# A change to a kernel

A Trainium2 kernel in raw Bass. Each change is traced through the code before it is run; then its result is given, and at the end why.

## The inputs

From the reference program:

~~~python
D_MODEL = 1024
BATCH = 1
SEQ = 256
DEPTH = 2
CHUNK = 64
N_MIXERS = 2
RMS_EPS = 1e-6
SWA_WINDOW = 128
SWA_CHUNKS = SWA_WINDOW // CHUNK
A_HEADS = 16
A_KV_HEADS = 4
A_GROUP = A_HEADS // A_KV_HEADS
A_HEAD_DIM = 64
A_Q_DIM = A_HEADS * A_HEAD_DIM
A_KV_DIM = A_KV_HEADS * A_HEAD_DIM
A_QKV_DIM = A_Q_DIM + 2 * A_KV_DIM
B_QK_HEADS = 8
B_V_HEADS = 16
B_HEAD_DIM = 128
B_QK_DIM = B_QK_HEADS * B_HEAD_DIM
B_V_DIM = B_V_HEADS * B_HEAD_DIM
B_CONV_DIM = 2 * B_QK_DIM + B_V_DIM
B_IN_DIM = B_CONV_DIM + B_V_DIM + 2 * B_V_HEADS
CONV_WIDTH = 4
D_FF_DENSE = 2816
N_EXPERTS = 8
TOP_K = 2
D_FF_EXPERT = 3584
kernel_name = 'hybrid_swa_sink_gdn_moe_trunk'
_drawn_inputs = setup_inputs
def setup_inputs(seed: int = 0) -> dict:
    key = jax.random.key(seed)
    ks = jax.random.split(key, 24)
    n_a = (DEPTH + 1) // 2
    n_b = DEPTH // 2
    f32 = jnp.float32
    def w(k, shape, fan_in):
        return jax.random.normal(k, shape, f32) * (fan_in ** -0.5)
    dt = jnp.exp(jax.random.uniform(ks[9], (n_b, B_V_HEADS), f32, np.log(1e-3), np.log(1e-1)))
    return {
        'x': jax.random.normal(ks[0], (BATCH, SEQ, D_MODEL), f32),
        'norm_g': 1.0 + 0.02 * jax.random.normal(ks[1], (DEPTH, 2, D_MODEL), f32),
        'final_norm_g': 1.0 + 0.02 * jax.random.normal(ks[2], (D_MODEL,), f32),
        'attn_w_qkv': w(ks[3], (n_a, D_MODEL, A_QKV_DIM), D_MODEL),
        'attn_b_qkv': 0.02 * jax.random.normal(ks[4], (n_a, A_QKV_DIM), f32),
        'attn_sinks': 0.5 * jax.random.normal(ks[5], (n_a, A_HEADS), f32),
        'attn_w_o': w(ks[6], (n_a, A_Q_DIM, D_MODEL), A_Q_DIM),
        'dn_w_in': w(ks[7], (n_b, D_MODEL, B_IN_DIM), D_MODEL),
        'dn_conv_w': w(ks[8], (n_b, CONV_WIDTH, B_CONV_DIM), CONV_WIDTH),
        'dn_a_log': jnp.log(jax.random.uniform(ks[10], (n_b, B_V_HEADS), f32, 1.0, 16.0)),
        'dn_dt_bias': dt + jnp.log(-jnp.expm1(-dt)),
        'dn_norm_g': 1.0 + 0.02 * jax.random.normal(ks[11], (n_b, B_HEAD_DIM), f32),
        'dn_w_o': w(ks[12], (n_b, B_V_DIM, D_MODEL), B_V_DIM),
        'ffn_w_gate': w(ks[13], (n_a, D_MODEL, D_FF_DENSE), D_MODEL),
        'ffn_w_up': w(ks[14], (n_a, D_MODEL, D_FF_DENSE), D_MODEL),
        'ffn_w_down': w(ks[15], (n_a, D_FF_DENSE, D_MODEL), D_FF_DENSE),
        'moe_w_router': w(ks[16], (n_b, D_MODEL, N_EXPERTS), D_MODEL),
        'moe_w_gate': w(ks[17], (n_b, N_EXPERTS, D_MODEL, D_FF_EXPERT), D_MODEL),
        'moe_w_up': w(ks[18], (n_b, N_EXPERTS, D_MODEL, D_FF_EXPERT), D_MODEL),
        'moe_w_down': w(ks[19], (n_b, N_EXPERTS, D_FF_EXPERT, D_MODEL), D_FF_EXPERT),
    }
def setup_inputs(seed=0):
    import zlib
    import numpy as np
    out = dict(_drawn_inputs(seed))
    spreads = {}
    factors = {}
    for name, (base, spread) in spreads.items():
        noise = np.random.default_rng([zlib.crc32(name.encode()), seed]).standard_normal(out[name].shape)
        drawn = base * np.exp(spread * noise) if base else spread * noise
        out[name] = jnp.asarray(drawn.astype(out[name].dtype))
    for name, factor in factors.items():
        out[name] = (out[name] * factor).astype(out[name].dtype)
    return out
~~~

## The kernel

This version passes the check below. Parts that the changes do not touch are left out, as marked.

~~~python
from contextlib import ExitStack
import numpy as np
import concourse.bass as bass
from concourse import mybir
ALU = mybir.AluOpType
ACT = mybir.ActivationFunctionType
F32 = mybir.dt.float32
F32R = mybir.dt.float32r
I32 = mybir.dt.int32
U32 = mybir.dt.uint32
AX_X = mybir.AxisListType.X
P = 128
SEQ = 256
TB = SEQ // P
D = 1024
KT = D // P
# ... lines 17 to 26 left out
GROUPS = 4
GH = VH // GROUPS
IN_DIM = 2 * QK_DIM + 2 * V_DIM + 2 * VH
NE = 8
FFE = 3584
ECH = 4
TURNS = 2 * NE
# ... lines 34 to 48 left out
    at, out = 0, []
# ... lines 50 to 61 left out
def trunk(nc, x, norm_g, final_norm_g, w_qkv, b_qkv, sinks, w_o, w_in, conv_w, a_log, dt_bias, dn_norm_g,
# ... lines 63 to 65 left out
    bank = [b[:, :] for b in psum]
    base = (nc.sbuf_base + 63) // 64 * 64
    KB = 1024
    def at(name, n, kb, dt=F32, parts=P):
        return nc.alloc_sbuf_tensor_at(name, [parts, n], dt, offset=base + int(kb * KB))
# ... lines 71 to 75 left out
    X = at("X", TB * D, 112)[:, :].rearrange("p (b d) -> p b d", b=TB)
# ... lines 77 to 114 left out
    h2hi = at("h2hi", TB * D, W0 + 0, F32R)[:, :].rearrange("p (b d) -> p b d", b=TB)
    h2lo = at("h2lo", TB * D, W0 + 8, F32R)[:, :].rearrange("p (b d) -> p b d", b=TB)
    sel = at("sel", TB * P, W0 + 20, F32R)[:, :].rearrange("p (b s) -> p b s", b=TB)
    selT = at("selT", TB * P, W0 + 21, F32R)
# ... lines 119 to 125 left out
    hTf = at("hTf", KT * SEQ, W0 + 34)[:, :].rearrange("p (k t) -> p k t", k=KT)
    gain3 = at("gain3", D, W0 + 42)
    H3 = at("H3", TB * D, W0 + 46)[:, :].rearrange("p (b d) -> p b d", b=TB)
    small_at = [0]
    def small(n):
        a = par[:, small_at[0]:small_at[0] + n]
        small_at[0] += n
        return a
    ms, rs = small(2), small(2)
    halfneg = small(8)
    sink8 = small(8)
    mx, nm, es, ssum, rsum = ([att[:, (w * NCH + n) * 8:(w * NCH + n + 1) * 8] for n in range(NCH)] for w in range(5))
    gcol = small(4 * KT)
    ba = small(TB * 2 * VH)
    sink16 = small(HEADS)
    convw = small(P)
    convw_v = convw.rearrange("p (w t) -> p w t", w=4)
    alog, dtb = small(VH), small(VH)
# ... lines 144 to 154 stand in the diff
    cwrow = at("cwrow", P, 131.875)
    grow = at("grow", P, 132.875, parts=4 * KT)
    def tb_(name):
        return tabs[:, TABLE[name]:TABLE[name] + P]
    ident = tb_("ident")
    with ExitStack() as ctx:
        def sem(name):
            if name not in sems:
                sems[name] = ctx.enter_context(nc.semaphore(name))
            return sems[name]
        landed = [sem(f"panel_landed{n}") for n in range(RAW)]
        hi_ready, lo_ready, panel_used = sem("hi_ready"), sem("lo_ready"), sem("panel_used")
        loads = sem("params_loaded")
        x_loaded, gain_loaded, tab_loaded = sem("x_loaded"), sem("gain_loaded"), sem("tab_loaded")
# ... lines 169 to 216 left out
        P_MOE = len(panels)
        EP = FFE // 256 * 3
        assert EP % RAW == 0 and EP % SPLIT == 0
        HEAD = 8
# ... lines 221 to 232 left out
        def last_turn(engine):
            again = engine.value_load(npass[0:1, 0:1], min_val=0, max_val=1)
            return again * NE + (NE - 1)
# ... lines 236 to 255 left out
        def _(sp):
            x_rows = x[0].rearrange("(b p) d -> p b d", p=P)
            sp.dma_start(ident, tab[:, 0:P]).then_inc(ident_loaded, 16)
            sp.dma_start(X[:, :, 0:D // 2], x_rows[:, :, 0:D // 2]).then_inc(x_loaded, 16)
            sp.dma_start(grow[:, :], norm_g.rearrange("l n (k p) -> (l n k) p", p=P)).then_inc(sem("rows_loaded"), 16)
            sp.dma_start(cwrow[:, :], conv_w[0].rearrange("w (t c) -> (w t) c", c=P)).then_inc(sem("rows_loaded"), 16)
            sp.dma_start(X[:, :, D // 2:], x_rows[:, :, D // 2:]).then_inc(x_late, 16)
            def panel(n, src, free):
                if free is not None:
                    sp.wait_ge(lo_ready, free)
                k = src.shape[1]
                sp.dma_start(slot(raw, n, RAW).rearrange("p (k n) -> p k n", k=k), src).then_inc(landed[n % RAW], 16)
# ... lines 268 to 271 left out
            sp.dma_start(bqkv[:, :], b_qkv.partition_broadcast(P)[:, 0]).then_inc(bias_loaded, 16)
            upto(3, RAW)
            sp.dma_start(abias, ali.rearrange("n p f -> p n f")).then_inc(bias_loaded, 16)
            sp.dma_start(sink16, sinks.partition_broadcast(P)[:, 0]).then_inc(bias_loaded, 16)
            upto(RAW, P_WO)
            sp.dma_start(tabs[:, P:], tab[:, P:]).then_inc(tab_loaded, 16)
            sp.dma_start(alog, a_log.partition_broadcast(P)[:, 0]).then_inc(loads, 16)
            sp.dma_start(dtb, dt_bias.partition_broadcast(P)[:, 0]).then_inc(loads, 16)
            sp.dma_start(wr.rearrange("p (k e) -> p k e", k=KT), w_router[0].rearrange("(k p) e -> p k e", p=P)).then_inc(loads, 16)
            upto(P_WO, P_FFN + 3)
            sp.wait_ge(sem("x_ready"), 2)
            sp.dma_start(wba[:, :].rearrange("p (k n) -> p k n", k=KT),
                         w_in[:, IN_DIM - 2 * VH:].rearrange("(k p) n -> p k n", p=P)).then_inc(phase_b_params, 16)
            sp.dma_start(ngain[:, :], dn_norm_g.partition_broadcast(P)[:, 0]).then_inc(phase_b_params, 16)
            upto(P_FFN + 3, P_MOE)
            sp.wait_ge(sem("o_done"), TB * GROUPS)
            sp.dma_start(gain3[:, :], norm_g[1, 1:2, :].partition_broadcast(P)[:, 0]).then_inc(gain_loaded, 16)
            def expert_panel(n, freed, src):
                sp.wait_ge(lo_ready, freed)
# ... lines 291 to 301 left out
            def body(e, it, following):
# ... lines 303 to 309 left out
                def down(c, at_):
                    for i in range(2 if c == ECH - 1 else 4):
                        r = c * 1024 + i * 256
                        panel_of(at_ + i, down_rows[bass.ds(e * FFE + r, 256), :].unsqueeze(0))
# ... lines 314 to 324 left out
            head()
            sp.wait_ge(sem("npass_ready"), 1)
            final = last_turn(sp)
            with sp.Fori(0, final) as it:
# ... lines 329 to 337 stand in the diff
        def _(pool):
            pool.memset(halfneg, -0.5).then_inc(sem("pool_const"), 1)
            pool.wait_ge(sem("pool_const"), 1)
            def rsqrt(dst, src, n, asked, count, scale):
                pool.wait_ge(sem(asked), count)
                pool.tensor_scalar(src, src, scale, EPS, ALU.mult, ALU.add).then_inc(sem("mean_ready"), 1)
                powers[0] += 1
                pool.wait_ge(sem("mean_ready"), powers[0])
                pool.tensor_tensor(dst, src, halfneg[:, 0:n], ALU.pow).then_inc(sem("rs_ready"), 1)
            powers = [0]
            def spread_g(g):
                for b in range(TB):
                    f_ = g32[:, b * VH + g * GH:b * VH + g * GH + GH].unsqueeze(2).broadcast_to([P, GH, P])
                    c_ = tb_("tri").unsqueeze(1).broadcast_to([P, GH, P])
                    i = pool.tensor_tensor(gm[:, 4 * b:4 * b + 4, :], c_, f_, ALU.mult)
                i.then_inc(sem("gm_ready"), 1)
            rsqrt(rs, ms, 2, "ms_ready", 1, 1.0 / D)
            for n in range(NCH - 1):
                s3 = sc[n][:, :].rearrange("p (j k) -> p j k", j=PAIRS)
                pool.wait_ge(sem("sums_ready"), n + 1)
                pool.tensor_tensor(s3, s3, rsum[n].unsqueeze(2).broadcast_to([P, PAIRS, P]), ALU.mult)\
                    .then_inc(sem("probs_ready"), 1)
            for m in range(1, 3):
                rsqrt(rs, ms, 2, "ms_ready", m + 1, 1.0 / D)
# ... lines 362 to 372 left out
            def off_diagonal(g, lv):
# ... lines 374 to 377 left out
                pool.tensor_tensor(o, A, m_, ALU.mult).then_inc(sem("off_ready"), 1)
            for g in range(GROUPS):
# ... lines 380 to 388 left out
                pool.tensor_tensor(E, E, tb_("tri").unsqueeze(1).broadcast_to([P, 8, P]), ALU.mult).then_inc(sem("masked"), 1)
# ... lines 390 to 409 left out
        def _(act):
            chain = [0]
            def link(i):
                chain[0] += 1
                i.then_inc(sem("act_chain"), 1)
                act.wait_ge(sem("act_chain"), chain[0])
            def hi(n, v):
# ... lines 417 to 419 left out
                act.copy(slot(whi, n, SPLIT), slot(raw, n, RAW)).then_inc(hi_ready, 1)
            hi_panels = Split(hi)
            def split_hi(norm):
                for j in range(4):
                    act.wait_ge(sem("hT_psum"), 4 * norm + j + 1)
# ... lines 425 to 428 left out
            def sum_squares():
                for b in range(TB):
                    i = act.activation(squares[:, b, :], X[:, b, :], ACT.Square, accum_out=ms[:, b:b + 1])
                i.then_inc(sem("ms_ready"), 1)
# ... lines 433 to 444 left out
            act.copy(vsh[HD:P, 1, :], qkv[0:HD, 1, QKV - 256:]).then_inc(sem("vsh_ready"), 1)
            hi_panels.upto(4)
            def heads_sb(f0, f1, step):
                for f in range(f0, f1, step):
                    act.wait_ge(sem("head_psum"), f + 1)
                    act.copy(head_dst(f), head_src(f)).then_inc(sem("head_sb"), 1)
# ... lines 451 to 489 left out
            act.wait_ge(sem("rs_ready"), 2)
            for c in range(FCH + 1):
                if c < FCH:
# ... lines 493 to 500 left out
                    act.copy(hhi[:, :], bank[2]).then_inc(sem("hhi_ready"), 1)
# ... lines 502 to 504 left out
            act.wait_ge(sem("rs_ready"), 3)
            act.wait_ge(phase_b_params, 32)
            act.copy(hhi[:, 0:256], wba[:, :]).then_inc(sem("wba_hi"), 1)
            act.wait_ge(loads, 48)
# ... lines 509 to 516 left out
            def gate_sums():
                act.wait_ge(sem("gsum_psum"), 1)
                act.activation(egc, bank[5][:, 0:32], ACT.Exp)
                act.copy(gc, bank[5][:, 0:32]).then_inc(sem("gate_act"), 1)
                act.wait_ge(sem("gate_dve"), 3)
                act.activation(etail, etail, ACT.Exp).then_inc(sem("gate_act"), 1)
# ... lines 523 to 529 left out
            def outputs_hi(g):
                for f in range(2):
                    act.wait_ge(sem("on_psum"), 2 * g + f + 1)
                    act.copy(onhi[:, f * 512:(f + 1) * 512], bank[f]).then_inc(sem("onhi_ready"), 1)
# ... lines 534 to 540 left out
            for g in range(GROUPS):
# ... lines 542 to 569 left out
                act.activation(E, E, ACT.Exp).then_inc(sem("decay_ready"), 1)
# ... lines 571 to 580 left out
                for lv in range(1, LEVELS):
                    u = g * (LEVELS - 1) + lv - 1
                    for b in range(TB):
                        act.wait_ge(sem("P_psum"), 2 * u + b + 1)
                        act.copy(Pm[:, 4 * b:4 * b + 4, :], four(2 + b)).then_inc(sem("P_ready"), 1)
                    if lv < LEVELS - 1:
                        v_ = g * (LEVELS - 2) + lv - 1
                        for b in range(TB):
                            act.wait_ge(sem("T_psum"), 2 * v_ + b + 1)
                            act.copy(T[:, 4 * b:4 * b + 4, :], four(b)).then_inc(sem("T_ready"), 1)
# ... lines 591 to 594 left out
                for b in range(TB):
                    i = act.copy(wT[:, 4 * b:4 * b + 4, :], four(4 + b))
                i.then_inc(sem("wT_ready"), 1)
                for b in range(TB):
                    act.wait_ge(sem("v_psum"), g * TB + b + 1)
                    act.copy(vnew, bank[2].rearrange("p (h d) -> p h d", h=GH)).then_inc(sem("v_ready"), 1)
                    act.wait_ge(sem("o_psum"), g * TB + b + 1)
                    for h in range(GH):
                        i = act.activation(osq[:, h * P:(h + 1) * P], bank[b][:, h * P:(h + 1) * P], ACT.Square,
                                           accum_out=ss8[:, 4 * b + h:4 * b + h + 1])
                    i.then_inc(sem("sq_ready"), 1)
                    if b == 0:
# ... lines 607 to 621 stand in the diff
                act.copy(slot(whi, n, SPLIT), slot(raw, n, RAW)).then_inc(hi_ready, 1)
            def silu(used, wide_):
                act.wait_ge(panel_used, used)
                for h in range(2 if wide_ else 1):
                    i = act.activation(esil[:, h * 512:(h + 1) * 512], bank[h], ACT.Silu)
                i.then_inc(sem("esil_ready"), 1)
            def hidden_hi(u, wide_):
                act.wait_ge(sem("ehT_psum"), u + 1)
                for h in range(2 if wide_ else 1):
                    i = act.copy(ehhi[:, h * 512:(h + 1) * 512], bank[6 + h])
                i.then_inc(sem("ehhi_ready"), 1)
            def picked_rows(done):
                for h in range(2):
                    act.wait_ge(sem("pick_psum"), done + (h + 1))
                    act.copy(picked[:, h * 512:(h + 1) * 512], bank[6 + h]).then_inc(sem("picked_ready"), 1)
            def gathered_hi(done):
                for h in range(2):
                    act.wait_ge(sem("gath_psum"), done + (h + 1))
                    act.copy(xhi[:, h * 512:(h + 1) * 512], bank[6 + h]).then_inc(sem("gxhi_ready"), 1)
            def output_hi(used):
                act.wait_ge(panel_used, used)
                for h in range(2):
                    i = act.copy(yhi[:, h * 512:(h + 1) * 512], bank[4 + h])
                i.then_inc(sem("yhi_ready"), 1)
            def body(it, last):
# ... lines 647 to 659 left out
                act.copy(selT[:, :], bank[6][:, 0:256]).then_inc(sem("selT_ready"), 1)
# ... lines 661 to 675 left out
                    return
                gathered_hi(it * 2 + 2)
                hi_upto(31, 35)
                hidden_hi(it * ECH + 3, False)
# ... lines 680 to 692 stand in the diff
            output_hi(final * EP + (P_MOE + EP))
        @block.vector
        def _(dve):
            chain = [0]
            def link(i):
                chain[0] += 1
                i.then_inc(sem("dve_chain"), 1)
                dve.wait_ge(sem("dve_chain"), chain[0])
            def lo(n, v):
                dve.wait_ge(hi_ready, v + 1)
                dve.tensor_tensor(slot(wlo, n, SPLIT), slot(raw, n, RAW), slot(whi, n, SPLIT).bitcast(F32),
                                  ALU.subtract).then_inc(lo_ready, 1)
            lo_panels = Split(lo)
            def norm(n, g_, h_):
                dve.wait_ge(gain_loaded, 16 * (n - 2))
                for b in range(TB):
                    i = dve.tensor_tensor_reduce(h_[:, b, :], X[:, b, :], X[:, b, :], 1.0, 0.0, ALU.mult, ALU.add,
                                                 ms[:, b:b + 1])
                i.then_inc(sem("ms_ready"), 1)
                dve.wait_ge(sem("rs_ready"), n + 1 + 3 * GROUPS)
                for b in range(TB):
                    i = dve.scalar_tensor_tensor(out=h_[:, b, :], in0=X[:, b, :], scalar=rs[:, b:b + 1], in1=g_,
                                                 op0=ALU.mult, op1=ALU.mult)
                i.then_inc(sem("h_ready"), 1)
            def split_lo(norm):
                for j in range(4):
                    dve.wait_ge(sem("xhi_ready"), 4 * norm + j + 1)
# ... lines 720 to 737 left out
            dve.tensor_copy(gcol, bank[4][:, 0:4 * KT]).then_inc(sem("gcol_ready"), 1)
            dve.wait_ge(sem("gcol_ready"), 1)
            split_lo(0)
            for c in range(3):
                lo_panels.upto(min(2 * c + 3, P_WO))
                dve.wait_ge(panel_used, 2 * c + 2)
                dve.wait_ge(sem("rs_ready"), 1)
# ... lines 745 to 759 left out
            def largest(n):
# ... lines 761 to 770 left out
                dve.tensor_tensor(es[n], sink8, mx[n], ALU.subtract).then_inc(sem("max_ready"), 1)
# ... lines 772 to 823 left out
            dve.tensor_tensor(hlo[:, 0:256], wba[:, :], hhi[:, 0:256].bitcast(F32), ALU.subtract).then_inc(sem("wba_lo"), 1)
            dve.wait_ge(sem("ba_psum"), 1)
            dve.wait_ge(sem("rs_ready"), 3)
            for b in range(TB):
                i = dve.tensor_scalar(ba[:, b * 32:(b + 1) * 32], bank[4][:, b * 32:(b + 1) * 32], rs[:, b:b + 1], None, ALU.mult)
# ... lines 829 to 833 left out
            twice = lambda t: t.unsqueeze(1).broadcast_to([P, TB, VH])
            dve.tensor_scalar(beta, beta, 1.0, None, ALU.add)
            link(dve.tensor_tensor(two(sa), a2, twice(dtb), ALU.add))
            dve.reciprocal(beta, beta)
            link(dve.tensor_scalar(sb_, sa, -1.0, None, ALU.mult))
            dve.tensor_tensor(sb_, sa, sb_, ALU.max).then_inc(sem("gate_dve"), 1)
            dve.wait_ge(sem("gate_act"), 2)
            link(dve.scalar_tensor_tensor(out=sb_, in0=sa, scalar=0.0, in1=sb_, op0=ALU.max, op1=ALU.add))
            dve.scalar_tensor_tensor(out=two(g32), in0=two(sb_), scalar=-1.0, in1=twice(alog),
                                     op0=ALU.mult, op1=ALU.mult).then_inc(sem("gate_dve"), 1)
            lo_panels.upto(P_IN + 4)
            dve.wait_ge(sem("gate_act"), 3)
            dve.scalar_tensor_tensor(out=ebeta, in0=beta, scalar=-1.0, in1=egc, op0=ALU.mult, op1=ALU.mult)
            dve.tensor_tensor(etail, bank[5][:, 32:64], gc, ALU.subtract).then_inc(sem("gate_dve"), 1)
# ... lines 848 to 853 stand in the diff
                for b in range(TB):
                    i = dve.tensor_scalar(group_part(g)[:, b, :], bank[6 + b], rs[:, b:b + 1], None, ALU.mult)
                i.then_inc(sem("z_scaled"), 1)
            def outputs_lo(g):
                for f in range(2):
                    dve.wait_ge(sem("onhi_ready"), 2 * g + f + 1)
                    s_ = slice(f * 512, (f + 1) * 512)
                    dve.tensor_tensor(onlo[:, s_], bank[f], onhi[:, s_].bitcast(F32), ALU.subtract).then_inc(sem("onlo_ready"), 1)
            def add_outputs(g, h, first_bank):
                dve.wait_ge(panel_used, WO[g, h] + 1)
                for b in range(TB):
                    s_ = X[:, b, h * 512:(h + 1) * 512]
                    i = dve.tensor_tensor(s_, s_, bank[first_bank(b, h)], ALU.add)
                return i
            def conv_taps(g, half):
                for w in (2, 1, 0):
                    s_ = 3 - w
                    for t in range(4 * half, 4 * half + 4):
                        if w == 2:
                            dve.wait_ge(sem("tap_ready"), 8 * g + t // 2 * 2 + 2)
                        i = dve.scalar_tensor_tensor(out=cvall[:, t, s_:], in0=conv_src(t)[:, 0:SEQ - s_],
                                                     scalar=tap(g, t, w), in1=cvall[:, t, s_:], op0=ALU.mult, op1=ALU.add)
                    if w:
                        link(i)
# ... lines 878 to 880 left out
            for g in range(GROUPS):
# ... lines 882 to 890 left out
                dve.tensor_reduce(ss8, qkT, AX_X, ALU.add).then_inc(sem("qk_sums"), 1)
# ... lines 892 to 899 left out
                dve.wait_ge(sem("rs_ready"), 3 + 3 * g + 1)
                r3 = r8.rearrange("p (b n) -> p b n", b=TB)
                link(dve.tensor_scalar(r3[:, :, 0:2], r3[:, :, 0:2], BH ** -0.5, None, ALU.mult))
                dve.tensor_tensor(qk, qk, r8.unsqueeze(2).broadcast_to([P, 8, P]), ALU.mult).then_inc(sem("qkn_ready"), 1)
# ... lines 904 to 937 left out
                for b in range(TB):
                    t_ = T[:, 4 * b:4 * b + 4, :]
                    dve.tensor_tensor(t_, eye, t_, ALU.subtract).then_inc(sem("T1_ready"), 1)
                ahead(2)
                for lv in range(1, LEVELS):
                    u = g * (LEVELS - 1) + lv - 1
                    for b in range(TB):
# ... lines 945 to 948 left out
                        dve.tensor_tensor(t_, t_, bank[4 + b].rearrange("p (n f) -> p n f", n=4), ALU.subtract)\
# ... lines 950 to 953 left out
                for b in range(TB):
# ... lines 955 to 957 left out
                    elif g + 1 < GROUPS:
                        z_scaled(g + 1)
                    dve.wait_ge(sem("rs_ready"), 3 + 3 * g + 2 + b)
                    o3 = otmp[b][:, :].rearrange("p (h d) -> p h d", h=GH)
                    link(dve.tensor_tensor(o3, bank[b].rearrange("p (h d) -> p h d", h=GH),
                                           r8[:, 4 * b:4 * b + 4].unsqueeze(2).broadcast_to([P, GH, BH]), ALU.mult))
                    z_ = group_part(g)[:, b, :]
                    dve.wait_ge(sem("zg_ready"), g + 1)
                    dve.tensor_tensor(z_, z_, otmp[b][:, :], ALU.mult).then_inc(sem("o_done"), 1)
                    if b == 0:
                        ahead(9)
            outputs_lo(GROUPS - 1)
            lo_panels.upto(P_MOE - 1)
# ... lines 971 to 1025 stand in the diff
                                  ALU.subtract).then_inc(lo_ready, 1)
            def hidden(u, used, wide_):
                dve.wait_ge(sem("esil_ready"), u + 1)
                dve.wait_ge(panel_used, used)
                for h in range(2 if wide_ else 1):
                    s_ = slice(h * 512, (h + 1) * 512)
                    i = dve.tensor_tensor(ehid[:, s_], bank[2 + h], esil[:, s_], ALU.mult)
                i.then_inc(sem("ehid_ready"), 1)
            def hidden_lo(u, wide_):
                dve.wait_ge(sem("ehhi_ready"), u + 1)
                for h in range(2 if wide_ else 1):
                    s_ = slice(h * 512, (h + 1) * 512)
                    i = dve.tensor_tensor(ehlo[:, s_], bank[6 + h], ehhi[:, s_].bitcast(F32), ALU.subtract)
                i.then_inc(sem("ehlo_ready"), 1)
            def select(turn):
                for b in range(TB):
                    i = dve.tensor_scalar(sel[:, b, :], tb_("iota"), pos[:, b, bass.ds(turn, 1)], None, ALU.is_equal)
                i.then_inc(sem("sel_ready"), 1)
            def gathered_lo(done):
                for h in range(2):
                    dve.wait_ge(sem("gxhi_ready"), done + (h + 1))
                    s_ = slice(h * 512, (h + 1) * 512)
                    dve.tensor_tensor(xlo[:, s_], bank[6 + h], xhi[:, s_].bitcast(F32), ALU.subtract)\
# ... lines 1049 to 1055 left out
            def add_output(it, weight, k):
                b, h = divmod(k, 2)
                dve.wait_ge(sem("comb_psum"), it * 4 + (k + 1))
                dve.wait_ge(sem("acc_added"), it * 4 + 1)
                s_ = X[:, b, h * 512:(h + 1) * 512]
                dve.scalar_tensor_tensor(out=s_, in0=bank[6 + k % 2], scalar=weight(b), in1=s_,
                                         op0=ALU.mult, op1=ALU.add).then_inc(sem("acc_added"), 1)
            def body(it, last):
# ... lines 1064 to 1084 left out
                if not last:
                    dve.wait_ge(sem("selT_ready"), it + 2)
# ... lines 1087 to 1095 left out
                    hidden_lo(it * ECH + 3, False)
                    return
                gathered_lo(it * 2 + 2)
                lo_upto(31, 35)
# ... lines 1100 to 1114 stand in the diff
            output_lo(final + 1)
            for k in range(4):
                add_output(final + 1, lambda b: cmb[:, b, NE:NE + 1], k)
            dve.wait_ge(sem("acc_added"), final * 4 + 9)
            norm(4, gain3[:, :], H3)
        @block.tensor
        def _(pe):
# ... lines 1122 to 1126 left out
            def xT(k, b):
                s_ = slice(k * SEQ + b * P, k * SEQ + (b + 1) * P)
# ... lines 1129 to 1131 left out
            def wide_panel(n, half, outs):
                use(n)
                for b in range(TB):
                    for k in range(4):
                        kt = half * 4 + k
                        i = triple(outs[b], *xT(kt, b), n, slice(k * 512, (k + 1) * 512), kt == 0, kt == KT - 1)
                i.then_inc(panel_used, 1)
                return n + 1
            def narrow_panel(n, outs):
                use(n)
                for b in range(TB):
                    for k in range(KT):
                        i = triple(outs[b], *xT(k, b), n, slice(k * 256, (k + 1) * 256), k == 0, k == KT - 1)
                i.then_inc(panel_used, 1)
                return n + 1
            def row_half(n, b, lhs, first, last):
                use(n)
                for k in range(2):
                    for h in range(2):
                        i = triple(bank[4 + 2 * b + h], *lhs(k, b), n, slice(k * 1024 + h * 512, k * 1024 + (h + 1) * 512),
# ... lines 1152 to 1155 left out
                    i = row_half(n, b, lhs, first, last)
                i.then_inc(panel_used, 1)
                return n + 1
            def transposed(h_, norm):
# ... lines 1160 to 1169 stand in the diff
                            i = pe.transpose(bank[j][:, kk * SEQ + b * P:kk * SEQ + (b + 1) * P],
                                             h_[:, b, k * P:(k + 1) * P], ident)
                    i.then_inc(sem("hT_psum"), 1)
            pe.wait_ge(ident_loaded, 16)
            pe.wait_ge(sem("rows_loaded"), 32)
            pe.transpose(bank[4][:, 0:4 * KT], grow[:, :], ident[0:4 * KT, 0:4 * KT])
            pe.transpose(bank[4][:, 4 * KT:4 * KT + P], cwrow[:, :], ident).then_inc(sem("rows_psum"), 1)
            transposed(X, 0)
# ... lines 1178 to 1474 left out
                            i = pe.matmul(o_, qdecT[:, m, :], S[:, h, :], start=False, stop=True)
                    i.then_inc(sem("o_psum"), 1)
            outputs_T(GROUPS - 1)
# ... lines 1478 to 1500 stand in the diff
                for j in range(first, end):
                    m, i = divmod(j, 4)
                    n = n0 + j
                    pe.wait_ge(lo_ready, done * EP + (n + 1))
                    for k in range(2):
                        kt = 2 * i + k
                        for h in range(2):
                            at_ = k * 1024 + h * 512
                            last = triple(bank[2 * m + h], *gxT(kt), n, slice(at_, at_ + 512), kt == 0, kt == KT - 1)
                    last.then_inc(panel_used, 1)
            def gate_up_half(n0, done, first, end):
                for j in range(first, end):
# ... lines 1513 to 1515 left out
                    for k in range(4):
                        kt = 4 * i + k
                        last = triple(bank[2 * m], *gxT(kt), n, slice(k * 512, (k + 1) * 512), kt == 0, kt == KT - 1)
                    last.then_inc(panel_used, 1)
            def down(n0, done, u, m0, m1, first, last):
                pe.wait_ge(sem("ehlo_ready"), u + 1)
                for m in range(m0, m1):
                    n = n0 + m
                    pe.wait_ge(lo_ready, done * EP + (n + 1))
                    for k in range(2):
                        s_ = slice((2 * m + k) * P, (2 * m + k + 1) * P)
# ... lines 1527 to 1555 left out
            def body(it, last):
# ... lines 1557 to 1559 left out
                pe.wait_ge(sem("selT_ready"), it + 1)
# ... lines 1561 to 1564 left out
                for k in (2, 3):
                    pe.wait_ge(sem("acc_added"), it * 4 + k)
                    scatter(k)
                down(B_MOE + D0, it, it * ECH, 0, 3, True, False)
                pe.wait_ge(sem("acc_added"), it * 4 + 4)
# ... lines 1570 to 1573 left out
                pe.wait_ge(sem("selT_ready"), it + 2)
                pe.wait_ge(sem("acc_added"), it * 4 + 5)
# ... lines 1576 to 1591 left out
                    gate_up(B_MOE + GN, it, 0, 8)
                down(B_MOE + (D3_LAST if last else D3), it, it * ECH + 3, 0, 2, False, True)
            pe.wait_ge(sem("zeroed"), 1)
            pick(0)
# ... lines 1596 to 1601 stand in the diff
            pe.wait_ge(sem("ylo_ready"), final + 2)
            pe.wait_ge(sem("ehlo_ready"), final * ECH + ECH)
            for k in range(4):
                if k >= 2:
                    pe.wait_ge(sem("acc_added"), final * 4 + (4 + k))
                scatter(k)
_INS = ["x", "norm_g", "final_norm_g", "attn_w_qkv", "attn_b_qkv", "attn_sinks", "attn_w_o", "dn_w_in", "dn_conv_w",
# ... lines 1609 to 1629 left out
~~~

## The check

Each version is built for the chip and then run in the instruction-level simulator with its race detector on. The run must end, and the outputs must be finite and agree with the reference within bounds. A version can fail by a data race, a semaphore race, a deadlock, NaN or inf, wrong values, a read of memory that it has not written, or a refusal by the build. The simulator fills memory that was never written with NaN and refuses most reads of bytes that still belong to an earlier tile.

## Change 1, to the kernel above

~~~diff
--- before.py
+++ after.py
@@ -144,11 +144,13 @@
     wr = small(KT * NE)
     g32, beta, gc, egc, ebeta, etail, sa, sb_ = (small(2 * VH) for _ in range(8))
     r8, ss8 = small(8), small(8)
-    lg, top, oh1, oh2, tmp8, msk = (small(TB * NE) for _ in range(6))
+    lg, top, oh1, oh2, tmp8 = (small(TB * NE) for _ in range(5))
     pos, cmb = (small(TB * (TURNS + 1)).rearrange("p (b e) -> p b e", b=TB) for _ in range(2))
     topi = small(TB * NE)
     gt, e2, cnt = small(4), small(4), small(1)
     assert small_at[0] <= 964
+    ranks = at("ranks", 6 * NE, 125.5)
+    own, earlier = ranks[:, 0:3 * NE], ranks[:, 3 * NE:6 * NE]
     wba = at("wba", KT * 2 * VH, W0 + 72.0 - 1)
     npass = at("npass", 1, 131.8125, I32)
     ngain = at("ngain", BH, W0 + 72)
@@ -329,9 +331,9 @@
                 e, following = sp.snap(it % NE), sp.snap((it + 1) % NE)
                 body(e, it, following)
             body(NE - 1, final, None)
+            sp.wait_ge(sem("h2_ready"), TB)
+            sp.dma_start(gain3[:, :], final_norm_g.rearrange("(a d) -> a d", a=1).partition_broadcast(P)[:, 0]).then_inc(gain_loaded, 16)
             sp.wait_ge(sem("h_ready"), 1)
-            sp.dma_start(gain3[:, :], final_norm_g.rearrange("(a d) -> a d", a=1).partition_broadcast(P)[:, 0]).then_inc(gain_loaded, 16)
-            sp.wait_ge(sem("h_ready"), 2)
             sp.dma_start(out[0].rearrange("(b p) d -> p b d", p=P), H3).then_inc(sem("out_stored"), 16)
             sp.wait_ge(sem("out_stored"), 16)
         @block.gpsimd
@@ -607,15 +609,12 @@
                         ahead(9)
             outputs_hi(GROUPS - 1)
             hi_panels.upto(P_MOE - 1)
-            act.wait_ge(sem("h_ready"), 1)
-            act.copy(h2hi, H3).then_inc(sem("h2hi_ready"), 1)
             for j in range(4):
                 act.wait_ge(sem("hT_psum"), 13 + j)
                 act.copy(hTf[:, 2 * j:2 * j + 2, :], bank[j].rearrange("p (k t) -> p k t", k=2)).then_inc(sem("hTf_ready"), 1)
-            act.wait_ge(sem("route_dve"), 1)
-            act.activation(e2[:, 0:2], e2[:, 0:2], ACT.Exp).then_inc(sem("route_act"), 1)
-            act.wait_ge(sem("npass_ready"), 1)
-            final = last_turn(act)
+            for b in range(TB):
+                act.wait_ge(sem("h2_ready"), b + 1)
+                act.copy(h2hi[:, b, :], H3[:, b, :]).then_inc(sem("h2hi_ready"), 1)
             def ehi(n, done):
                 act.wait_ge(landed[n % RAW], done * (16 * EP // RAW) + 16 * (n // RAW + 1))
                 act.wait_ge(panel_used, done * EP + (n - SPLIT + 1))
@@ -680,13 +679,18 @@
                 hi_upto(35, 39)
                 silu(used(UN), True)
                 hi_upto(39, EP)
-            act.wait_ge(sem("zeroed"), 1)
+            for i in range(3):
+                ehi(P_MOE + i, 0)
+            act.wait_ge(sem("route_dve"), 1)
+            act.activation(e2[:, 0:2], e2[:, 0:2], ACT.Exp).then_inc(sem("route_act"), 1)
             picked_rows(0)
             gathered_hi(0)
-            for i in range(7):
+            for i in range(3, 7):
                 ehi(P_MOE + i, 0)
             silu(P_MOE + 4, True)
             ehi(P_MOE + 7, 0)
+            act.wait_ge(sem("npass_ready"), 1)
+            final = last_turn(act)
             with act.Fori(0, final) as it:
                 body(it, False)
             body(final, True)
@@ -848,6 +852,10 @@
             dve.wait_ge(sem("gate_act"), 4)
             lo_panels.upto(P_IN + 6)
             dve.wait_ge(tab_loaded, 16)
+            dve.wait_ge(loads, 48)
+            w3 = wr.rearrange("p (k e) -> p k e", k=KT)
+            dve.tensor_tensor(w3, w3, gcol[:, 3 * KT:4 * KT].unsqueeze(2).broadcast_to([P, KT, NE]), ALU.mult)
+            dve.memset(ranks[:, :], 0.0).then_inc(sem("router_ready"), 1)
             def z_scaled(g):
                 dve.wait_ge(panel_used, PROJ[g, 5] + 1)
                 dve.wait_ge(sem("ch_psum"), 2 * g + 1)
@@ -971,55 +979,22 @@
             for h in range(2):
                 add_outputs(GROUPS - 1, h, lambda b, h: 4 + 2 * b + h).then_inc(sem("x_ready"), 1)
             dve.wait_ge(sem("x_ready"), 6)
-            norm(3, gain3[:, :], H3)
-            dve.wait_ge(sem("h2hi_ready"), 1)
-            dve.tensor_tensor(h2lo, H3, h2hi.bitcast(F32), ALU.subtract).then_inc(sem("h2lo_ready"), 1)
-            dve.wait_ge(sem("logit_psum"), 1)
-            link(dve.tensor_copy(lg, bank[4][:, 0:TB * NE]))
-            topu = topi.bitcast(U32)
             for b in range(TB):
-                i = dve.max(top[:, b * NE:(b + 1) * NE], lg[:, b * NE:(b + 1) * NE])
-            link(i)
+                i = dve.tensor_tensor_reduce(H3[:, b, :], X[:, b, :], X[:, b, :], 1.0, 0.0, ALU.mult, ALU.add, ms[:, b:b + 1])
+            i.then_inc(sem("ms_ready"), 1)
+            dve.memset(selT[:, :].bitcast(F32), 0.0).then_inc(sem("selT_ready"), 1)
+            for h in range(2):
+                i = dve.memset(bank[4 + h], 0.0)
+            i.then_inc(sem("zeroed"), 1)
+            dve.wait_ge(gain_loaded, 16)
+            dve.wait_ge(sem("rs_ready"), 4 + 3 * GROUPS)
             for b in range(TB):
-                i = dve.max_index(topu[:, b * NE:(b + 1) * NE], top[:, b * NE:(b + 1) * NE], lg[:, b * NE:(b + 1) * NE])
-            link(i)
-            link(dve.tensor_copy(tmp8, topu))
-            t3 = top.rearrange("p (b e) -> p b e", b=TB)
-            i3 = tmp8.rearrange("p (b e) -> p b e", b=TB)
-            dve.tensor_tensor(e2[:, 0:2], t3[:, :, 1], t3[:, :, 0], ALU.subtract).then_inc(sem("route_dve"), 1)
+                dve.scalar_tensor_tensor(out=H3[:, b, :], in0=X[:, b, :], scalar=rs[:, b:b + 1], in1=gain3[:, :],
+                                         op0=ALU.mult, op1=ALU.mult).then_inc(sem("h2_ready"), 1)
             for b in range(TB):
-                dve.tensor_scalar(oh1[:, b * NE:(b + 1) * NE], tb_("iota")[:, 0:NE], i3[:, b, 0:1], None, ALU.is_equal)
-                i = dve.tensor_scalar(oh2[:, b * NE:(b + 1) * NE], tb_("iota")[:, 0:NE], i3[:, b, 1:2], None, ALU.is_equal)
-            link(i)
-            dve.tensor_tensor(msk, oh1, oh2, ALU.add).then_inc(sem("route_dve"), 1)
-            dve.wait_ge(sem("route_act"), 1)
-            link(dve.tensor_scalar(gt[:, 0:2], e2[:, 0:2], 1.0, None, ALU.add))
-            link(dve.reciprocal(gt[:, 0:2], gt[:, 0:2]))
-            link(dve.tensor_tensor(gt[:, 2:4], gt[:, 0:2], e2[:, 0:2], ALU.mult))
-            for b in range(TB):
-                s_ = slice(b * NE, (b + 1) * NE)
-                i = dve.tensor_scalar(cmb[:, b, 1:NE + 1], oh1[:, s_], gt[:, b:b + 1], None, ALU.mult)
-            link(i)
-            for b in range(TB):
-                s_ = slice(b * NE, (b + 1) * NE)
-                i = dve.scalar_tensor_tensor(out=cmb[:, b, 1:NE + 1], in0=oh2[:, s_], scalar=gt[:, 2 + b:3 + b], in1=cmb[:, b, 1:NE + 1],
-                                             op0=ALU.mult, op1=ALU.add)
-            link(i)
-            dve.tensor_copy(cmb[:, :, NE + 1:], cmb[:, :, 1:NE + 1])
-            dve.tensor_copy(cmb[:, :, 0:1], cmb[:, :, NE:NE + 1])
-            dve.wait_ge(sem("rank_psum"), 1)
-            by_block = lambda t: t.rearrange("p (b e) -> p b e", b=TB)
-            link(dve.tensor_tensor(pos[:, :, 0:NE], by_block(bank[5][:, 0:TB * NE]), by_block(msk), ALU.mult))
-            link(dve.tensor_scalar(pos[:, :, 0:NE], pos[:, :, 0:NE], -1.0, None, ALU.add))
-            dve.tensor_scalar(pos[:, :, NE:TURNS], pos[:, :, 0:NE], -float(P), None, ALU.add)
-            dve.tensor_scalar(pos[:, :, TURNS:], pos[:, :, 0:1], -float(2 * P), None, ALU.add)
-            link(dve.tensor_reduce(cnt, bank[5][:, 16:16 + NE], AX_X, ALU.max))
-            link(dve.tensor_scalar(cnt, cnt, float(P) + 0.5, 1.0, ALU.is_gt, ALU.mult))
-            link(dve.tensor_copy(npass[:, :], cnt))
-            dve.tensor_copy(gt[:, 0:1], gt[:, 0:1]).then_inc(sem("npass_ready"), 1)
-            dve.tensor_copy(gt[:, 1:2], gt[:, 1:2]).then_inc(sem("acc_added"), 1)
-            dve.wait_ge(sem("npass_ready"), 1)
-            final = last_turn(dve)
+                dve.wait_ge(sem("h2hi_ready"), b + 1)
+                i = dve.tensor_tensor(h2lo[:, b, :], H3[:, b, :], h2hi[:, b, :].bitcast(F32), ALU.subtract)
+            i.then_inc(sem("h2lo_ready"), 1)
             def elo(n, done):
                 dve.wait_ge(hi_ready, done * EP + (n + 1))
                 dve.tensor_tensor(slot(wlo, n, SPLIT), slot(raw, n, RAW), slot(whi, n, SPLIT).bitcast(F32),
@@ -1100,15 +1075,65 @@
                 hidden_lo(it * ECH + 3, False)
                 lo_upto(35, EP)
                 hidden(it * ECH + 4, used(D3), True)
-            dve.memset(selT[:, :].bitcast(F32), 0.0).then_inc(sem("selT_ready"), 1)
-            for h in range(2):
-                i = dve.memset(bank[4 + h], 0.0)
-            i.then_inc(sem("zeroed"), 1)
+            elo(P_MOE, 0)
+            dve.wait_ge(sem("logit_psum"), 1)
+            for b in range(TB):
+                i = dve.tensor_copy(lg[:, b * NE:(b + 1) * NE], bank[6 + b][:, 0:NE])
+            link(i)
+            topu = topi.bitcast(U32)
+            for b in range(TB):
+                i = dve.max(top[:, b * NE:(b + 1) * NE], lg[:, b * NE:(b + 1) * NE])
+            link(i)
+            for b in range(TB):
+                i = dve.max_index(topu[:, b * NE:(b + 1) * NE], top[:, b * NE:(b + 1) * NE], lg[:, b * NE:(b + 1) * NE])
+            link(i)
+            link(dve.tensor_copy(tmp8, topu))
+            t3 = top.rearrange("p (b e) -> p b e", b=TB)
+            i3 = tmp8.rearrange("p (b e) -> p b e", b=TB)
+            for b in range(TB):
+                dve.tensor_scalar(oh1[:, b * NE:(b + 1) * NE], tb_("iota")[:, 0:NE], i3[:, b, 0:1], None, ALU.is_equal)
+                i = dve.tensor_scalar(oh2[:, b * NE:(b + 1) * NE], tb_("iota")[:, 0:NE], i3[:, b, 1:2], None, ALU.is_equal)
+            link(i)
+            msk = own[:, 0:TB * NE]
+            dve.tensor_tensor(earlier[:, NE:2 * NE], oh1[:, 0:NE], oh2[:, 0:NE], ALU.add)
+            link(dve.tensor_tensor(msk, oh1, oh2, ALU.add))
+            dve.tensor_tensor(earlier[:, 2 * NE:], own[:, 0:NE], own[:, NE:2 * NE], ALU.add).then_inc(sem("masks_ready"), 1)
+            link(dve.tensor_tensor(e2[:, 0:2], t3[:, :, 1], t3[:, :, 0], ALU.subtract))
+            dve.tensor_tensor(e2[:, 0:2], e2[:, 0:2], rs, ALU.mult).then_inc(sem("route_dve"), 1)
+            dve.wait_ge(sem("rank_psum"), 1)
+            by_block = lambda t: t.rearrange("p (b e) -> p b e", b=TB)
+            dve.tensor_reduce(cnt, bank[0][:, 2 * NE:3 * NE], AX_X, ALU.max)
+            link(dve.tensor_tensor(pos[:, :, 0:NE], by_block(bank[0][:, 0:TB * NE]), by_block(msk), ALU.mult))
+            link(dve.tensor_scalar(pos[:, :, 0:NE], pos[:, :, 0:NE], -1.0, None, ALU.add))
             select(0)
+            dve.tensor_scalar(pos[:, :, NE:TURNS], pos[:, :, 0:NE], -float(P), None, ALU.add)
+            dve.tensor_scalar(pos[:, :, TURNS:], pos[:, :, 0:1], -float(2 * P), None, ALU.add)
+            link(dve.tensor_scalar(cnt, cnt, float(P) + 0.5, 1.0, ALU.is_gt, ALU.mult))
+            link(dve.tensor_copy(npass[:, :], cnt))
+            dve.tensor_copy(cnt, cnt).then_inc(sem("npass_ready"), 1)
+            elo(P_MOE + 1, 0)
             gathered_lo(0)
-            for i in range(HEAD):
+            elo(P_MOE + 2, 0)
+            dve.wait_ge(sem("route_act"), 1)
+            link(dve.tensor_scalar(gt[:, 0:2], e2[:, 0:2], 1.0, None, ALU.add))
+            link(dve.reciprocal(gt[:, 0:2], gt[:, 0:2]))
+            link(dve.tensor_tensor(gt[:, 2:4], gt[:, 0:2], e2[:, 0:2], ALU.mult))
+            for b in range(TB):
+                s_ = slice(b * NE, (b + 1) * NE)
+                i = dve.tensor_scalar(cmb[:, b, 1:NE + 1], oh1[:, s_], gt[:, b:b + 1], None, ALU.mult)
+            link(i)
+            for b in range(TB):
+                s_ = slice(b * NE, (b + 1) * NE)
+                i = dve.scalar_tensor_tensor(out=cmb[:, b, 1:NE + 1], in0=oh2[:, s_], scalar=gt[:, 2 + b:3 + b], in1=cmb[:, b, 1:NE + 1],
+                                             op0=ALU.mult, op1=ALU.add)
+            link(i)
+            dve.tensor_copy(cmb[:, :, NE + 1:], cmb[:, :, 1:NE + 1])
+            dve.tensor_copy(cmb[:, :, 0:1], cmb[:, :, NE:NE + 1]).then_inc(sem("acc_added"), 1)
+            for i in range(3, HEAD):
                 elo(P_MOE + i, 0)
             hidden(0, B_MOE, True)
+            dve.wait_ge(sem("npass_ready"), 1)
+            final = last_turn(dve)
             with dve.Fori(0, final) as it:
                 body(it, False)
             body(final, True)
@@ -1160,10 +1185,8 @@
                 for j in range(4):
                     if norm == 0:
                         pe.wait_ge(x_late if j >= 2 else x_loaded, 16)
-                    elif norm < 3:
+                    else:
                         pe.wait_ge(sem("x_ready"), 2 * (norm - 1) + j // 2 + 1)
-                    else:
-                        pe.wait_ge(sem("h_ready"), 1)
                     for kk in range(2):
                         for b in range(TB):
                             k = 2 * j + kk
@@ -1478,23 +1501,19 @@
             pe.wait_ge(sem("onlo_ready"), 2 * GROUPS)
             for i in range(4):
                 output(GROUPS - 1, i, bank[4 + 2 * (i % 2) + i // 2])
-            transposed(H3, 3)
-            pe.wait_ge(sem("hTf_ready"), 4)
-            for b in range(TB):
-                for k in range(KT):
-                    i = pe.matmul(bank[4][:, b * NE:(b + 1) * NE], hTf[:, k, b * P:(b + 1) * P], wr[:, k * NE:(k + 1) * NE],
+            transposed(X, 3)
+            pe.wait_ge(sem("router_ready"), 1)
+            for k in range(KT):
+                if k % 2 == 0:
+                    pe.wait_ge(sem("hTf_ready"), k // 2 + 1)
+                for b in range(TB):
+                    i = pe.matmul(bank[6 + b][:, 0:NE], hTf[:, k, b * P:(b + 1) * P], wr[:, k * NE:(k + 1) * NE],
                                   start=k == 0, stop=k == KT - 1)
             i.then_inc(sem("logit_psum"), 1)
-            pe.wait_ge(sem("route_dve"), 2)
-            pe.matmul(bank[5][:, 0:NE], tb_("tri"), msk[:, 0:NE], start=True, stop=True)
-            pe.matmul(bank[5][:, NE:2 * NE], tb_("ones"), msk[:, 0:NE], start=True, stop=False)
-            pe.matmul(bank[5][:, NE:2 * NE], tb_("tri"), msk[:, NE:2 * NE], start=False, stop=True)
-            pe.matmul(bank[5][:, 2 * NE:3 * NE], tb_("ones"), msk[:, 0:NE], start=True, stop=False)
-            pe.matmul(bank[5][:, 2 * NE:3 * NE], tb_("ones"), msk[:, NE:2 * NE], start=False, stop=True)\
-                .then_inc(sem("rank_psum"), 1)
+            pe.wait_ge(sem("masks_ready"), 1)
+            pe.matmul(bank[0][:, 0:3 * NE], tb_("tri"), own, start=True, stop=False)
+            pe.matmul(bank[0][:, 0:3 * NE], tb_("ones"), earlier, start=False, stop=True).then_inc(sem("rank_psum"), 1)
             pe.wait_ge(sem("h2lo_ready"), 1)
-            pe.wait_ge(sem("npass_ready"), 1)
-            final = last_turn(pe)
             def gxT(k):
                 return xhi[:, k * P:(k + 1) * P], xlo[:, k * P:(k + 1) * P]
             def gate_up(n0, done, first, end):
@@ -1596,6 +1615,8 @@
             gather(0)
             pe.wait_ge(sem("gxlo_ready"), 2)
             gate_up(P_MOE, 0, 0, 8)
+            pe.wait_ge(sem("npass_ready"), 1)
+            final = last_turn(pe)
             with pe.Fori(0, final) as it:
                 body(it, False)
             body(final, True)
~~~

### Trace

1. The hunks in order.
 - Layout: `msk` leaves the `small` area. `ranks` (48 floats, 192 bytes) sits at KB 125.5, viewed as `own` and `earlier`.
 - SP: the second `gain3` load waits `h2_ready` >= 2, and the store waits `h_ready` >= 1.
 - ScalarE: `hTf` copies come before two per-block `h2hi` copies. Three `ehi` panels precede the Exp, the `zeroed` wait goes, and `last_turn` moves later.
 - VectorE early: `wr` is scaled by `gcol`, `ranks` is cleared, `router_ready` is new.
 - VectorE norm 3: written out with `h2_ready`. The clears of `selT` and banks 4 and 5 come first. Routing moves after `elo(P_MOE, 0)`.
 - TensorE: transposes X, puts logits in banks 6 and 7, ranks in bank 0 with two matmuls, and `last_turn` later.

2. Does the router still compute the same thing? `gcol` has 4*8 columns from `norm_g.rearrange("l n k ...")`, so columns 24:32 are l=1, n=1, the gain of this norm. `wr` is `(k e)`, and `[P, KT, NE]` matches it with gain p of tile k. Logits of raw X times gained `wr` lack only the per-token `rs`, which is positive, so `max` and `max_index` choose the same experts. `e2` is multiplied by `rs`, both [P, 2] with one column per block, before Exp. The algebra holds.

3. Who writes `wr` and `gcol` first? `dve.wait_ge(loads, 48)` covers the three 16-count DMAs, `wr` the last. `gcol` is a VectorE copy followed by a wait on `gcol_ready`. TensorE waits `router_ready` before its logits. Closed.

4. Ranks by hand. `own` is [m0, m1, 0]. `earlier` is [0, m0, m0+m1], the zeros from the memset. Bank 0 then holds tri·m0, tri·m1 + ones·m0, and ones·(m0+m1), as the five removed matmuls gave. `cnt` reduces columns 16:24, the totals. `link` on `msk` precedes the add that reads `own`, and `masks_ready` is on the last write. The first matmul starts over all 24 columns and the second accumulates, one group in one bank.

5. Does `ranks` overlay something live? Its bytes are 125.5 KB to 125.6875 KB. X ends at 120 KB, and `npass` is at 131.8125. The lines placing `tabs`, `par` and their neighbours are left out; nothing printed overlaps it.

6. Can TensorE overwrite banks 0-3 or read X too early? With norm 3 the wait is `x_ready` >= 5 + j//2: 5 for j = 0, 1 (columns 0:512) and 6 for j = 2, 3. The adds increment once per 512-column half, so each transpose reads finished columns. Banks 0 and 1 were last read for `onhi` and `onlo`; `onlo_ready` >= 2*GROUPS precedes the last output, and `onlo` follows `onhi`. Banks 2 and 3 fed earlier stages that those outputs depend on.

7. Do the logits collide with output readers? Banks 6 and 7 are read by `add_outputs` for b = 1. The j = 2 transposes wait `x_ready` >= 6 earlier in the TensorE stream, and the Trainium skill's TensorE page says matmuls complete in program order. Each block has its own bank, so two interleaved accumulation groups do not clear each other's written-bits. At k = 0, 2, 4, 6 the wait is `hTf_ready` 1, 2, 3, 4, matching two k-tiles per copy. The rank matmul in bank 0 follows wait 4, so ScalarE has left bank 0.

8. Does pick overwrite logits, or gate_up overwrite ranks? The `lg` copies precede `masks_ready`, which TensorE awaits before pick uses banks 6 and 7. Bank 0 is read for `cnt` and `pos` before VectorE can run `gathered_lo(0)`; TensorE waits `gxlo_ready` >= 2 before `gate_up`. Both orders close.

9. The early clears. `selT` and banks 4 and 5 are cleared after `x_ready` >= 6, when VectorE's own last reads of banks 4 and 5 are done and TensorE has finished the output panel. Until the first body, printed TensorE work uses banks 0-3, 6 and 7, so the zeros survive. TensorE still waits `zeroed` before pick. ScalarE lost that wait, but `picked_rows` waits `pick_psum`, incremented after it. The old tenant of `selT`'s bytes is left out; the phase feeding the final output is complete.

10. `H3` is now written before the `gain_loaded` wait. Does that lose an order? The SP DMA behind it waited `o_done` and `lo_ready`, which VectorE itself raises, so no third engine's order came through it. `h2_ready` 1 and 2 release the copies by block; `h2lo` waits `h2hi_ready` 1 and 2. The later norm 4 write of `H3` follows those reads.

11. Counts. `ms_ready` still gets one increment here, and `rs_ready` waits 4 + 12 = 16, then 17 in norm 4. `h_ready` is raised only by norm 4, and SP now waits 1. `gain_loaded` is 16, then 32; the second load waits both reads of `gain3`.

12. Deadlock? ScalarE runs three `ehi` before the Exp. The last needs `panel_used` >= P_MOE + 3 - SPLIT. With SPLIT 3 or more it is met by the earlier panels; with SPLIT 2 it needs an expert panel whose gather stands behind this very `ehi`, a cycle. SPLIT's value is in a left-out line; the printed assertion permits 2, 3, 6 or 7. The split at three, in both ScalarE and VectorE, fits SPLIT of at least 3 but does not prove it. The rest of the chain runs: `elo` 0, logits, masks, `route_dve`, rank, `sel_ready`, pick, gather, `gathered_lo`. `route_dve` comes before the `rank_psum` wait, so Exp never waits on a later step.

13. Gates and late values. `cmb` is finished under `link`, and `acc_added` = 1 now rides on its last write; `add_output` waits at least 1. `select(0)` follows the linked `pos` columns, and later `pos` columns precede further links. `npass` is copied under `link` before `npass_ready`; every engine waits it before `last_turn`, and `final` is first used in the loops. No use precedes its definition.

14. The riskiest accesses are the earlier PSUM writes to banks 0-3, closed by `x_ready` 5 and 6 with `onlo_ready`. What remains open is the unseen placement at 125.5 KB and SPLIT. No printed line leads to a failure, so a pass is forecast, with a deadlock as the less likely outcome.

Verdict before the run: it passes the check (chance of passing: 80 in 100).

### Result

The version passed the check. It also gave the right result on a Trainium2 chip.

## Why change 1 passed

A near version read memory that it had not written, or went out of bounds:

~~~text
RuntimeError: Attempt to read data for sbuf tensor par_56 (id: 13) accessed memory that's uninitialized
~~~

From that version to this one:

~~~diff
--- before.py
+++ after.py
@@ -1111,5 +1111,5 @@
             link(dve.tensor_scalar(cnt, cnt, float(P) + 0.5, 1.0, ALU.is_gt, ALU.mult))
             link(dve.tensor_copy(npass[:, :], cnt))
-            dve.tensor_copy(gt[:, 0:1], gt[:, 0:1]).then_inc(sem("npass_ready"), 1)
+            dve.tensor_copy(cnt, cnt).then_inc(sem("npass_ready"), 1)
             elo(P_MOE + 1, 0)
             gathered_lo(0)
~~~

The weak spot is the instruction that only carries the `npass_ready` increment. In the old order the gates stood ahead of it: `dve.reciprocal(gt[:, 0:2], gt[:, 0:2])` filled `gt` before `dve.tensor_copy(gt[:, 0:1], gt[:, 0:1]).then_inc(sem("npass_ready"), 1)`.

The change moves every write of `gt` behind `elo(P_MOE + 2, 0)` and `dve.wait_ge(sem("route_act"), 1)`, so at the carrier `gt` is still unwritten. The near version kept the old carrier. Its run stopped on uninitialized data in `par_56`; `gt` comes from `small`, which slices `par`, and the one differing line is that carrier.

This version writes `dve.tensor_copy(cnt, cnt)` instead. `cnt` was filled by `dve.tensor_reduce(cnt, ...)` from bank 0 and rewritten under `link`; `npass` is copied from it under another `link`. The carrier therefore reads written bytes, and its increment follows the completed write of `npass`.

The deciding rule, that memory must be written before it is read, comes from the stated check and the message. A copy onto itself is still a read. The other old carrier, on `gt[:, 1:2]` for `acc_added`, is gone: that increment now rides on the last `cmb` copy.

The trace in hindsight. The forecast was right, but the near version's hazard was not named: step 13 checks `npass` and `link` and passes over the operand of the carrier, `cnt` in place of `gt`.

Step 12: "permits 2, 3, 6 or 7" is incomplete: EP is 3584 // 256 * 3 = 42, so `EP % SPLIT == 0` also permits 1, 14, 21 and 42.

Step 13: "`cmb` is finished under `link`" is false: only columns 1 to NE are linked; the two closing copies are not, and `acc_added` rides on the second.

Step 5 (placement at 125.5 KB), the old tenants in steps 6 and 9, and SPLIT in step 12 rested on left-out lines. The pass settles that SPLIT is at least 3, since 1 or 2 would close the cycle described, and that no overlap at 125.5 KB broke this run.

To carry over. When a computation is moved later, check each instruction left behind that serves only to carry a semaphore increment: its operand must still have been written by then, even when it copies a tile onto itself.
